# A change to a kernel

A Trainium2 kernel in raw Bass. Each change is traced through the code before it is run; then its result is given, and at the end why.

## The inputs

From the reference program:

~~~python
D_MODEL = 1024
BATCH = 1
SEQ = 1024
DEPTH = 1
DEC_BATCH = 8
DEC_SEQ = 4
PAST_LEN = 512
PAGE_SIZE = 128
HEAD_DIM = 64
MIX_W = D_MODEL
RW_W = MIX_W // 2
ATT_W = MIX_W - RW_W
RW_HEADS = RW_W // HEAD_DIM
ATT_HEADS = ATT_W // HEAD_DIM
IDX_HEADS = 4
IDX_DIM = 64
MAX_TOPK = 256
Q_BLOCK = 128
W_LORA = 64
A_LORA = 64
G_LORA = 128
GN_EPS = 64e-5
LN_EPS = 1e-5
D_FF = 11 * D_MODEL // 4
CONV_W = 3
NUM_BUCKETS = 32
MAX_DISTANCE = 128
DEEPNORM_ALPHA = (2 * DEPTH) ** 0.25
DEEPNORM_BETA = (8 * DEPTH) ** -0.25
SHIFT_COLS = 3 * RW_W + W_LORA + A_LORA + G_LORA
ATT_COLS = 3 * ATT_W + IDX_HEADS * IDX_DIM + IDX_DIM + IDX_HEADS
IN_COLS = SHIFT_COLS + ATT_COLS
kernel_name = 'rwkv7_dsa_hybrid_step'
~~~

The reference program's inputs, by name, type and shape:

~~~text
x_prompt: float32 [1, 1024, 1024]
x_sample: float32 [8, 4, 1024]
cache_k: float32 [1, 40, 128, 8, 64]
cache_v: float32 [1, 40, 128, 8, 64]
cache_kidx: float32 [1, 40, 128, 64]
page_table: int32 [8, 4]
state_wkv: float32 [1, 8, 8, 64, 64]
state_shift: float32 [1, 8, 1, 1792]
state_conv: float32 [1, 8, 2, 2816]
rel_bias: float32 [32, 8]
w_in: float32 [1, 1024, 3652]
shift_mu: float32 [1, 1792]
rw_w0: float32 [1, 512]
rw_w_up: float32 [1, 64, 512]
rw_a0: float32 [1, 512]
rw_a_up: float32 [1, 64, 512]
rw_g_up: float32 [1, 128, 512]
rw_k_k: float32 [1, 512]
rw_k_a: float32 [1, 512]
rw_r_k: float32 [1, 8, 64]
rw_gn_g: float32 [1, 512]
rw_gn_b: float32 [1, 512]
w_out: float32 [1, 1024, 1024]
ln1_g: float32 [1, 1024]
ln1_b: float32 [1, 1024]
ffn_w_up: float32 [1, 1024, 5632]
ffn_conv_w: float32 [1, 3, 2816]
ffn_conv_b: float32 [1, 2816]
ffn_w_down: float32 [1, 2816, 1024]
ln2_g: float32 [1, 1024]
ln2_b: float32 [1, 1024]
~~~

## The kernel

This version passes the check below. Parts that the changes do not touch are left out, as marked.

~~~python
import math
from contextlib import ExitStack
import numpy as np
import concourse.bass as bass
from concourse import mybir
F32 = mybir.dt.float32
F16 = mybir.dt.float16
I32 = mybir.dt.int32
U32 = mybir.dt.uint32
ALU = mybir.AluOpType
ACT = mybir.ActivationFunctionType
AX = mybir.AxisListType
# ... lines 13 to 41 left out
DC = math.exp(-0.5)
# ... lines 43 to 78 left out
FIRST_ITEM = {12: (("derive", 0),), 22: (("place", 0), ("lmix", 0)), 23: (("lmix", 1), ("lshift", 0)),
              24: (("lshift", 1), ("ltanh", 0), ("scale", 0, 0)), 25: (("ltanh", 1), ("scale", 0, 1), ("shift", 0, 0)),
              26: (("square", 0), ("scale", 0, 2), ("shift", 0, 1)), 27: (("ss", 0), ("ln", 0), ("shift", 0, 2)),
              28: (("norm", 0), ("gate", 0)), 29: (("scan", 0), ("exp", 0, 0), ("exp", 0, 1)), 30: (("km", 0), ("fin", 0, 0)),
              31: (("fin", 0, 1), ("fin", 0, 2))}
# ... lines 84 to 104 left out
            steps.append(("mx", u - 1))
        if u + 1 < n:
            steps.append(("ex", u + 1))
        for step in FIRST_ITEM.get(u, ()):
            steps.append(("rw", step))
    return steps
WI_STEP = (0, 1)
def plan_banks():
    b = Banks()
    b.last_of_slab = {}
    def cols(slab, halves=(0, 1), by=("act", "act")):
        for m in halves:
            for n in range(3):
                b.add(("col", slab, m, n), by[m])
        b.last_of_slab[slab] = len(b.by) - 1
    def token_rows(slab, by, first=1, ahead=None, amid=lambda: None):
        for t in range(first if ahead is None else ahead):
            b.add(("row", slab, t), by)
        b.add(("part", slab), by)
        b.add(("row", slab, first), by)
        amid()
        for t in (TQ, *range(first + 1, TQ)):
            b.add(("row", slab, t), by)
        b.last_of_slab[slab] = len(b.by) - 1
    for h in range(H):
        b.add(("bias", h), BIAS_BY[h % 2])
    cols(SL_QI)
    cols(SL_KI, (0,))
    for n, (j, k0) in enumerate(INDEX_BLOCKS):
        for h in range(IH):
            b.add(("index", j, k0, h), "act")
            if (n, h) == WI_STEP:
                b.add(("wi", 0), "act")
        if n in BIAS_STEPS:
            b.add(BIAS_STEPS[n], "act")
    for k in range(2):
        b.add(("sindex", k), "act")
    b.add(("row", SL_V, 0), "act")
    token_rows(SL_V, "act", 1, 0, lambda: [b.add(("sisum", k), "dve") for k in range(2)])
    token_rows(SL_V + 1, "act")
    for s in range(SL_Q, SL_RW + 6):
        cols(s)
    cols(SL_RW + 6, (0,))
    for kind, u in att_order():
        if kind == "col":
            b.add(("col", SL_RW + 6, 1, u), "act")
            b.last_of_slab[SL_RW + 6] = len(b.by) - 1
            continue
        if kind == "rw":
            rw_step_banks(b, *u)
            continue
        if kind[0] == "s":
            sample_banks(b, kind, u)
            continue
        j, hp = UNITS[u]
        if kind == "lg":
            for q in range(1 if j < 4 else 2):
                for h in (2 * hp, 2 * hp + 1):
                    b.add(("lg", j, h, q), "dve")
        if kind == "pt":
            for h in (2 * hp, 2 * hp + 1):
                for q in range(len(blocks4(j))):
                    b.add(("pt", j, h, q), pt_by(j, h, q))
        if kind == "av":
            b.add(("av", j, hp), "dve")
    rw_banks(b)
    late_banks(b, cols, token_rows)
    return b
def sample_banks(b, kind, g):
    if kind == "slogits":
        for k in (1, 0):
            b.add(("slg", g, k), "dve")
    if kind == "sprobs":
        for k in range(2):
            b.add(("spt", g, k), "act")
    if kind == "svalues":
        b.add(("sav", g), "act")
    if kind == "sheads":
        b.add(("sat", g), "act")
NI = 2 * HP
# ... lines 185 to 196 stand in the diff
             (2, "tl", 3): ("zx",), (2, "sm", 1): ("zwt",), (2, "am"): ("zws",), (2, "xi"): ("zy",), (2, "bv"): ("zst",), (2, "lp", 1): ("zcen",),
             (3, "bo"): ("zout",), (2, "gh"): ("zvar",), (2, "exp", 0): ("zrstd",), (3, "lx", 3): ("zfo",), (3, "tl", 1): ("zmxl",)}
RW_DRAIN = (
    ("lp", "b", 3), ("ch", "c", 1), ("rstd", "d"), ("ch", "c", 2), ("lx", "b", 3), ("ch", "c", 3), ("lp", "b", 4), ("ch", "c", 4), ("zg", "d"),
    ("fo", "d", 0), ("fo", "d", 1), ("fo", "d", 2), ("ch", "c", 5), ("lx", "b", 4), ("ch", "c", 6), ("lp", "b", 5), ("mxl", "d"), ("y", "c"),
    ("ch", "c", 7), ("lx", "b", 5), ("cen", "c"), ("wz", "b"), ("var", "c"), ("gh", "b"), ("ry", "b"), ("ch", "b", 0), ("rstd", "c"),
    ("ch", "b", 1), ("split", "", 0), ("ch", "b", 2), ("ch", "b", 3), ("ch", "b", 4), ("ch", "b", 5), ("ch", "b", 6), ("fo", "c", 0), ("fo", "c", 1),
    ("y", "b"), ("split", "", 1), ("zg", "c"), ("fo", "c", 2), ("cen", "b"), ("mxl", "c"), ("ch", "b", 7), ("out", "b", 0), ("var", "b"),
    ("out", "b", 1), ("rstd", "b"), ("zg", "b"), ("out", "b", 2), ("out", "b", 3), ("out", "b", 4), ("fo", "b", 0), ("fo", "b", 1),
    ("fo", "b", 2), ("mxl", "b"))
def rw_order():
    steps = []
    for k in range(1, NI + 1):
        items = {"p": k, "a": k - 1, "b": k - 2, "c": k - 3, "d": k - 4}
        for kind, who, *x in RW_PERIOD:
            if who == "z0":
                if k == 1:
                    steps.append((kind, 0))
                continue
            first = k == 1 and who == "a" and kind in ("fin", "norm", "exp", "km")
            if not 0 <= items[who] < NI or first:
                continue
            steps.append((kind, items[who], *x))
            steps += [(name, 0) for name in RW_SAMPLE.get((k, kind, *x), ())]
    first = [n for n, step in enumerate(RW_PERIOD) if step == RW_DRAIN[0]][0]
    items = {"a": NI, "b": NI - 1, "c": NI - 2, "d": NI - 3}
    for kind, who, *x in RW_PERIOD[:first]:
        if who in ("b", "c", "d"):
            steps.append((kind, items[who], *x))
    for kind, who, *x in RW_DRAIN:
        steps.append((kind, *x) if kind == "split" else (kind, items[who], *x))
    return steps
RW_BANKS = {
    "gate": (("zw", "act"), ("za", "act")), "ss": (("ss", "dve"),), "bo": (("bo", "dve"),), "bv": (("bv", "act"),),
    "am": (("am", 0, "act"), ("am", 1, "act")), "wz": (("wz", 0, "act"), ("wz", 1, "act")),
    "gh": (("gr", 0, "dve"), ("gr", 1, "dve"), ("h", 0, "dve"), ("h", 1, "dve")),
    "ry": (("y0", 0, "act"), ("y0", 1, "act")),
    "y": (("y", "dve"),), "cen": (("cen", "act"),), "var": (("var", "act"),), "zg": (("zg", "dve"),),
    "zgate": (("zzw", "dve"), ("zza", "dve"), ("zzg", "act")), "zsquare": (("zss", "dve"),), "zbo": (("zbo", "dve"),),
    "ztl": (("ztl", "act"),), "zsm": (("zsm", "dve"), ("zam", "dve")), "za2": (("za2", "act"), ("zbv", "act")),
    "zx": (("zx", "dve"),), "zwt": (("zwt", 0, "act"), ("zwt", 1, "act"), ("zz", "act")),
    "zws": (("zws", 0, "dve"), ("zws", 1, "dve")), "zy": (("zys", "act"), ("zyu", 0, "dve"), ("zyu", 1, "dve")),
    "zload": tuple(("zload", c, "act") for c in range(HP)), "zout": tuple(("zout", c, "act") for c in range(HP)),
    "zst": tuple(("zst", c, "dve") for c in range(HP)), "zcen": (("zcen", "act"),), "zvar": (("zvar", "act"),)}
def rw_step_banks(b, kind, i, *x):
    for name, *y, by in RW_BANKS.get(kind, ()):
        b.add((name, i, *y), by)
    if kind == "ch":
        b.add(("ch", i, *x), "dve")
    if kind == "tl":
        b.add(("tl", i, *x), "act")
    if kind == "sm":
        for h in range(2):
            b.add(("sm", i, *x, h), "dve")
    if kind == "lp":
        for m in range(2):
            b.add(("p", i, *x, m), "act")
        b.add(("t", i, *x), "act")
    if kind == "lx":
        for e in range(2):
            b.add(("x", i, *x, e), "dve")
def rw_banks(b):
    for step in rw_order():
        rw_step_banks(b, *step)
def ln1_order():
    steps = []
    for t in range(TQ + 1 + 2):
        if t == TQ - 2:
            steps.append(("part", t))
        if t <= TQ:
            steps.append(("row", t))
        if t >= 2:
            steps.append(("t1", t - 2))
        if t == TQ:
            steps += [("up", (0, 0)), ("up", (1, 0))]
        if t == TQ + 1:
            steps += [("up", (0, 1)), ("up", (1, 1))]
    return steps
UP_EARLY = 2
UP_PLAIN = 3
TH2, TC = TOK // 2, TOK // 4
HKEEP, HSPILL = 8, 11
UP_PRODUCTS = (("a", "x11"), ("d", "t3"), ("c", "t1"), ("b", "t2"), ("a", "x21"), ("d", "t4"), ("c", "x22"))
UP_GROUPS = ((0, 2), (2, 4), (4, 6), (6, 7))
UP_BANKS = (("b", "dve"), ("a", "act"), ("d", "dve"), ("c", "dve"))
# ... lines 282 to 361 left out
    before, upto = j < t, j <= t
# ... lines 363 to 380 left out
def step_kernel(nc, i, o):
    ctx = ExitStack()
    with ctx:
# ... lines 384 to 405 left out
        MXH = [halves(MX0 + q * half, KT // 2, TOK) for q in range(2)]
        MXL = [halves(MX0 + q * half + half // 2, KT // 2, TOK) for q in range(2)]
# ... lines 408 to 546 left out
        def emptied(eng, name):
            n = plan.number(name)
            eng.wait_ge(freed[plan.by[n]], plan.nth[n])
# ... lines 550 to 727 left out
        SM = [words(a, 8, 4, C) for a in SETS]
        TL = [words(a + 2048, 4, 3, P) for a in SETS]
        AM = [words(a + 3584, 8, C) for a in SETS]
        AL = [[words(a + 4096 + 512 * n, 8, C) for n in range(2)] for a in SETS]
        WZ = [words(a + 4096, 8, P) for a in SETS]
# ... lines 733 to 794 left out
        def rw_sync(sp, load_slab):
# ... lines 796 to 807 left out
            for n in range(2, NI):
                sp.wait_ge(shifted, 3 * n)
                rw_raw_dma(sp, n)
                if n == 3:
                    emptied(sp, ("zout", 0, HP - 1))
# ... lines 813 to 821 left out
                if n >= 5 and n % 2 == 1:
                    c = (n - 5) // 2
                    emptied(sp, ("ch", 2 * c + 1, 7))
                    sp.dma_start(o["wkv_p"][c], ST[:, 2 * TQ, :]).then_inc(wkv_out, 16)
            sp.wait_ge(p_done, NI)
            emptied(sp, ("bo", NI - 1))
# ... lines 828 to 835 left out
            for c in range(2, HP):
                emptied(sp, ("ch", 2 * c + 1, 7))
                sp.dma_start(o["wkv_p"][c], ST[:, 2 * TQ, :]).then_inc(wkv_out, 16)
        def rw_tensor(pe, mm, out_halves):
            low = {"zw": (BOTH[0], 0, WAUP), "za": (BOTH[1], 0, WAUP), "zg": (slice(0, P), 1, GUP)}
# ... lines 841 to 853 left out
            def ss(i):
# ... lines 855 to 857 left out
                channel_sums("ss", i, ONES2, TM)
            def bo(i):
                pe.wait_ge(rk_ready, i + 1)
                channel_sums("bo", i, ONES2, TM)
            def tl(i, blk):
                if blk == 0:
                    pe.wait_ge(p_done, i + 1)
                b = open_bank(pe, ("tl", i, blk))
# ... lines 866 to 868 left out
            def score_products(i, bp):
                bs = [open_bank(pe, ("sm", i, bp, h)) for h in range(2)]
# ... lines 871 to 889 left out
            def bv(i):
                sm, tlq = SM[i % 2], TL[i % 2]
                if i == 0:
                    pe.wait_ge(rconsts_in, 16)
                emptied(pe, ("tl", i, 3))
                emptied(pe, ("sm", i, 1, 1))
                b = open_bank(pe, ("bv", i))
                for n, (k, h) in enumerate(units):
                    for s in BOTH:
                        last = mm(b[s, D * n:D * n + D], sm[s, n, 2, :], tlq[s, k, 0, D * h:D * h + D], True, True)
# ... lines 900 to 936 left out
            def wz(i):
                x, kb = XI[i % 2], KB[i % 2]
                emptied(pe, ("bv", i))
# ... lines 940 to 951 left out
            def gh(i):
# ... lines 953 to 974 left out
            def ry(i):
                w, t, sm = WZ[i % 2], TL[i % 2], SM[i % 2]
                bs = [open_bank(pe, ("y0", i, m)) for m in range(2)]
                for k in range(4):
                    for h in range(2):
                        for m in range(2):
                            mm(bs[m][BOTH[h], C * k:C * k + C], t[BOTH[m], k, 0, D * h:D * h + D], sm[BOTH[m], 4 * h + k, 3, :],
                               True, False)
                    for h in range(2):
                        for m in range(2):
                            last = mm(bs[m][BOTH[h], C * k:C * k + C], w[BOTH[m], 4 * h + k, D:P], sm[BOTH[m], 4 * h + k, 1, :],
# ... lines 986 to 988 left out
            def ch(i, n):
# ... lines 990 to 993 left out
                else:
                    emptied(pe, ("ch", i, n - 1) if n else ("ch", i - 1, 7))
                b = open_bank(pe, ("ch", i, n))
# ... lines 997 to 999 left out
            def y(i):
                emptied(pe, ("gr", i, 1))
                emptied(pe, ("ch", i, 6))
# ... lines 1003 to 1014 left out
            def zg(i):
                low_rank(i, "zg")
# ... lines 1017 to 1021 left out
            def zgate(_):
                pe.wait_ge(gup_in, 16)
                for name in ("zw", "za", "zg"):
# ... lines 1025 to 1032 left out
            def zbo(_):
                pe.wait_ge(zrk_ready, 1)
                channel_sums("zbo", 0, ONES2, flat(ZSQ), P)
            def ztl(_):
                pe.wait_ge(zp_done, 1)
                b = open_bank(pe, ("ztl", 0))
# ... lines 1039 to 1043 left out
            def zsm(_):
                b = open_bank(pe, ("zsm", 0))
# ... lines 1046 to 1056 left out
            def za2(_):
                emptied(pe, ("ztl", 0))
                emptied(pe, ("zam", 0))
                b = open_bank(pe, ("za2", 0))
# ... lines 1061 to 1090 left out
            def zload(_):
                pe.wait_ge(s_in, 16 * 4 * HP)
                for c in range(HP):
                    b = open_bank(pe, ("zload", 0, c))
# ... lines 1095 to 1097 left out
            def zout(_):
                pe.wait_ge(zs_done, 1)
                for c in range(HP):
                    b = open_bank(pe, ("zout", 0, c))
                    for n in range(NB // 2):
                        last = nc.tensor.transpose(b[:, P * n:P * n + P], SZ[:, c, P * n:P * n + P], IDN)
                    last.then_inc(filled, 1)
            def zws(_):
                emptied(pe, ("zload", 0, HP - 1))
                emptied(pe, ("zwt", 0, 1))
                for e in range(2):
                    b = open_bank(pe, ("zws", 0, e))
                    for h4 in range(4):
                        s = BOTH[h4 % 2]
                        last = mm(b[rows_of(h4), :], ZWT[s, e, h4 // 2, :], SZ[s, pair_of(e, h4), :], True, True)
                    last.then_inc(filled, 1)
            def zy(_):
                b = open_bank(pe, ("zys", 0))
                for c in range(HP):
                    for n in range(NB):
                        for s in BOTH:
                            last = mm(b[s, NS * c + NT * n:NS * c + NT * n + NT], SZ[s, c, D * n:D * n + D],
                                      ZKR[s, c, 1, NT * n:NT * n + NT], True, True)
                last.then_inc(filled, 1)
                pe.wait_ge(zu_ready, 2)
                bs = [open_bank(pe, ("zyu", 0, q)) for q in range(2)]
                for e, h4 in heads:
                    r = rows_of(h4)
                    mm(bs[h4 // 2][BOTH[h4 % 2], NS * e:NS * e + NS], ZTL[r, e, 0, :], ZSM[r, e, 3, :], e == 0, False)
                for e in range(2):
                    for n in range(NB):
                        for h4 in range(4):
                            r = rows_of(h4)
                            last = mm(bs[h4 // 2][BOTH[h4 % 2], NS * e + NT * n:NS * e + NT * n + NT], ZUE[r, e, D * n:D * n + D],
                                      ZSM[r, e, 1, NT * n:NT * n + NT], False, e == 1 and n == NB - 1)
                            if (e, n) == (1, NB - 1) and h4 % 2 == 1:
                                last.then_inc(filled, 1)
            def zst(_):
                pe.wait_ge(zv_ready, 2)
                for c in range(HP):
                    e = c // 2
                    b = open_bank(pe, ("zst", 0, c))
                    for h in range(2):
                        r = rows_of(2 * (c % 2) + h)
                        mm(b[BOTH[h], :], ZTL[r, e, 1, :], ZUE[r, e, :], True, False)
                    for h in range(2):
                        r = rows_of(2 * (c % 2) + h)
                        last = mm(b[BOTH[h], :], ZTL[r, e, 2, :], ZVE[r, e, :], False, True)
                    last.then_inc(filled, 1)
            def zcen(_):
                pe.wait_ge(zy_ready, 1)
                channel_sums("zcen", 0, CEN, flat(ZY), P)
            def zvar(_):
                emptied(pe, ("zcen", 0))
                channel_sums("zvar", 0, ONES2, flat(ZSQ), P)
            steps = {"gate": gate, "ss": ss, "bo": bo, "tl": tl, "sm": score_products, "am": am, "bv": bv, "lp": level_products,
                     "lx": level_update, "wz": wz, "gh": gh, "ry": ry, "ch": ch, "y": y, "cen": cen, "var": var, "zg": zg, "out": out,
                     "zgate": zgate, "zsquare": zsquare, "zbo": zbo, "ztl": ztl, "zsm": zsm, "za2": za2, "zx": zx, "zwt": zwt,
                     "zws": zws, "zy": zy, "zst": zst, "zcen": zcen, "zvar": zvar, "zload": zload, "zout": zout}
            def step(kind, *at):
                if kind in steps:
                    steps[kind](*at)
            return step
        def rw_scalar(act, link, split):
            def lmix(n):
                if n == 0:
                    act.wait_ge(rawl_in, 64)
                    act.wait_ge(derived_ready, 1)
                    act.wait_ge(state_placed, 1)
                act.activation(LOR[:, n, :], RAWL[:, n, 1:UC + 1], ACT.Copy, scale=OMMU[:, 12 + n:13 + n]).then_inc(lor_scaled, 1)
            def ltanh(n):
                act.wait_ge(lor_shifted, n + 1)
                if n == 0:
                    act.activation(LOR[0:D, 0, :], LOR[0:D, 0, :], ACT.Tanh).then_inc(lor_ready, 1)
                else:
                    act.activation(LOR[:, 1, :], LOR[:, 1, :], ACT.Tanh, scale=0.5).then_inc(lor_tanh, 1)
            def scale(i, n):
                c = i // 2
                dst, slot, tile = ((KS, 1, 4 + c), (RS, 0, c), (VS, 2, 8 + c))[n]
                if n == 0:
                    act.wait_ge(raw_in, 48 * (i + 1))
                    if i:
# ... lines 1180 to 1185 stand in the diff
                b = wait_job(act, ("zw", i))
                act.activation(SG, b[:, :], ACT.Tanh, bias=W0H[:, c], scale=0.5).then_inc(freed["act"], 1)
                b = wait_job(act, ("za", i))
                act.activation(THA, b[:, :], ACT.Tanh, bias=A0H[:, c], scale=0.5).then_inc(freed["act"], 1)
                emptied(act, ("zw", i))
                act.activation(SG, SG, ACT.Copy, bias=0.5, scale=0.5).then_inc(gates_ready, 1)
            def square(i):
                act.wait_ge(shifted, 3 * i + 1)
                if i:
                    act.wait_ge(filled, plan.number(("bo", i - 1)) + 1)
                act.activation(TM, KS, ACT.Square, scale=KKP[:, i // 2:i // 2 + 1]).then_inc(sq_ready, 1)
            def exp(i, n):
                if n == 0:
                    act.wait_ge(ll_ready, i + 1)
                    ll = LL.rearrange("p (n t) -> p n t", t=C)
                    act.activation(EX[:, :, 1:C + 1], ll, ACT.Exp, scale=-DC)
                if n == 1:
                    act.activation(E2, LL, ACT.Exp, scale=DC).then_inc(exp_ready, 1)
            def ln(i):
                emptied(act, ("ss", i))
                link(act.activation(TM2, TM2, ACT.Ln))
            def norm(i):
                act.activation(TM2, TM2, ACT.Exp, scale=-0.5).then_inc(norm_ready, 1)
            def tl(i, blk):
                if (i, blk) == (0, 0):
                    act.wait_ge(heads_lo, len(UNITS))
                if (i, blk) == (1, 0):
                    act.wait_ge(zp_done, 1)
                b = wait_job(act, ("tl", i, blk))
                act.activation(KB[i % 2][:, blk:8:4, 0, :], b[:, 0:P].rearrange("p (h i) -> p h i", h=2), ACT.Copy)
                act.activation(flat(TL[i % 2][:, blk, :, :]), b[:, P:512], ACT.Copy).then_inc(freed["act"], 1)
            def am(i):
                for h in range(2):
                    b = wait_job(act, ("am", i, h))
                    act.activation(flat(AM[i % 2][:, 4 * h:4 * h + 4, :]), b[:, 0:4 * C], ACT.Copy).then_inc(freed["act"], 1)
            def bv(i):
                b = wait_job(act, ("bv", i))
                act.activation(KB[i % 2][:, :, 1, :], b.rearrange("p (u i) -> p u i", i=D), ACT.Copy).then_inc(freed["act"], 1)
            def level_products(i, l):
                for m in range(2):
                    b = wait_job(act, ("p", i, l, m))
                    act.activation(flat(PP[i % 2][:, m, :, :]), b[:, 0:4 * 32], ACT.Copy).then_inc(freed["act"], 1)
                b = wait_job(act, ("t", i, l))
                act.activation(TI[i % 2].rearrange("p a b c -> p (a b c)"), b[:, :], ACT.Copy).then_inc(freed["act"], 1)
            def wz(i):
                for q in range(2):
                    b = wait_job(act, ("wz", i, q))
                    act.activation(flat(WZ[i % 2][:, 4 * q:4 * q + 4, :]), b[:, :], ACT.Copy, scale=-1.0).then_inc(freed["act"], 1)
            def ry(i):
                if i:
                    emptied(act, ("y", i - 1))
                for m in range(2):
                    b = wait_job(act, ("y0", i, m))
                    act.activation(Y0[:, :, m, :], b[:, 0:4 * C].rearrange("p (k t) -> p k t", t=C), ACT.Copy).then_inc(freed["act"], 1)
            def cen(i):
                if i:
                    emptied(act, ("zg", i - 1))
                b = wait_job(act, ("cen", i))
                act.activation(NORM[i][1], b[:, :], ACT.Square)
                act.activation(NORM[i][2], b[:, :], ACT.Copy).then_inc(freed["act"], 1)
            def var(i):
                b = wait_job(act, ("var", i))
                act.activation(NORM[i][3], b[:, :], ACT.Ln, bias=GNEPS, scale=1.0 / D).then_inc(freed["act"], 1)
            def rstd(i):
                emptied(act, ("var", i))
                act.activation(NORM[i][3], NORM[i][3], ACT.Exp, scale=-0.5).then_inc(rstd_ready, 1)
            def fo(i, n):
                if n < 2:
                    return
                emptied(act, ("zg", i))
                act.activation(MXH[0][:, i // 2, HT * (i % 2):HT * (i % 2) + HT], NORM[i][4], ACT.Copy, scale=XS).then_inc(fo_hi, 1)
            def zgate(_):
                emptied(act, ("zza", 0))
                link(act.activation(ZA, ZA, ACT.Tanh, scale=0.5))
                act.activation(ZA, ZA, ACT.Copy, bias=0.5, scale=0.5).then_inc(zg_ready, 1)
                b = wait_job(act, ("zzg", 0))
                act.activation(flat(ZGG), b[:, 0:P], ACT.Copy).then_inc(freed["act"], 1)
            def zexp(_):
                act.wait_ge(zll_ready, 1)
                act.activation(ZE1, ZLL, ACT.Exp, scale=-DC)
# ... lines 1266 to 1273 left out
            def ztl(_):
                b = wait_job(act, ("ztl", 0))
# ... lines 1276 to 1278 left out
            def za2(_):
                b = wait_job(act, ("za2", 0))
# ... lines 1281 to 1290 left out
            def zload(_):
                for c in range(HP):
                    b = wait_job(act, ("zload", 0, c))
                    act.activation(SZ[:, c, :], b[:, :], ACT.Copy).then_inc(freed["act"], 1)
            def zout(_):
                for c in range(HP):
                    b = wait_job(act, ("zout", 0, c))
# ... lines 1298 to 1305 left out
            def zvar(_):
                b = wait_job(act, ("zvar", 0))
                act.activation(flat(ZRS), b[:, 0:P], ACT.Ln, bias=GNEPS, scale=1.0 / D).then_inc(freed["act"], 1)
            def zrstd(_):
                emptied(act, ("zvar", 0))
                act.activation(ZRS, ZRS, ACT.Exp, scale=-0.5).then_inc(zr_ready, 1)
            def zfo(_):
                act.wait_ge(zfo_ready, 1)
                act.activation(MXH[0][:, :, T:TOK], ZFO, ACT.Copy, scale=XS).then_inc(zfo_hi, 1)
            steps = {"lmix": lmix, "ltanh": ltanh, "scale": scale, "gate": gate, "square": square, "exp": exp, "ln": ln, "norm": norm, "tl": tl, "am": am, "bv": bv,
                     "lp": level_products, "wz": wz, "ry": ry, "cen": cen, "var": var, "rstd": rstd, "fo": fo,
                     "zgate": zgate, "zexp": zexp, "zln": zln, "split": wsplit, "ztl": ztl, "za2": za2, "zwt": zwt,
                     "zy": zy, "zcen": zcen, "zvar": zvar, "zrstd": zrstd, "zfo": zfo, "zload": zload, "zout": zout}
# ... lines 1319 to 1322 left out
        def rw_vector(dve, link):
# ... lines 1324 to 1349 left out
            def shift(i, n):
# ... lines 1351 to 1356 left out
            def ss(i):
                b = wait_job(dve, ("ss", i))
# ... lines 1359 to 1369 left out
            def bon(i):
                b = wait_job(dve, ("bo", i))
                dve.tensor_tensor(BON[:, i % 3, :], b[:, :], VS, ALU.mult).then_inc(freed["dve"], 1)
            def fin(i, n):
# ... lines 1374 to 1392 left out
            def score_products(i, bp):
                if (i, bp) == (0, 0):
                    dve.wait_ge(masks_in, 16)
                for h in range(2):
                    b = wait_job(dve, ("sm", i, bp, h))
# ... lines 1398 to 1400 left out
            def xi(i):
# ... lines 1402 to 1404 left out
                emptied(dve, ("sm", i, 1, 1))
# ... lines 1406 to 1415 left out
            def gh(i):
# ... lines 1417 to 1423 left out
                if i:
                    emptied(dve, ("ch", i - 1, 7))
# ... lines 1426 to 1431 left out
            def ch(i, n):
# ... lines 1433 to 1437 left out
                b = wait_job(dve, ("ch", i, n))
                dve.scalar_tensor_tensor(ST[:, 8 * g + n + 1, :], b[:, 0:D], DCC[:, c, 8 * g + n:8 * g + n + 1], HD3[:, n, :], ALU.mult,
                                         ALU.add).then_inc(freed["dve"], 1)
            def y(i):
                emptied(dve, ("y0", i, 1))
                if i == 0:
                    emptied(dve, ("zout", 0, HP - 1))
                b = wait_job(dve, ("y", i))
                dve.tensor_tensor(NORM[i][0], b[:, :], Y0.rearrange("p a b c -> p (a b c)"), ALU.add).then_inc(freed["dve"], 1)
            def fo(i, n):
# ... lines 1448 to 1454 left out
                if n == 2:
                    b = wait_job(dve, ("zg", i))
                    dve.scalar_tensor_tensor(FO, FO, GNB[:, c], b[:, :], ALU.add, ALU.mult).then_inc(freed["dve"], 1)
            def mxl(i):
# ... lines 1459 to 1466 left out
            def zshift(_):
# ... lines 1468 to 1476 left out
            def zgate(_):
# ... lines 1478 to 1496 left out
            def zbo(_):
                b = wait_job(dve, ("zbo", 0))
                dve.tensor_tensor(ZBON, b[:, 0:P].rearrange("p (c t) -> p c t", t=NS), VZ, ALU.mult).then_inc(freed["dve"], 1)
            def zfin(_):
# ... lines 1501 to 1507 left out
            def zsm(_):
                b = wait_job(dve, ("zsm", 0))
# ... lines 1510 to 1513 left out
                emptied(dve, ("zsm", 0))
# ... lines 1515 to 1544 left out
            def zfo(_):
# ... lines 1546 to 1551 left out
            def zmxl(_):
# ... lines 1553 to 1555 left out
            steps = {"derive": derive, "place": place, "lshift": lshift, "ltanh": ltanh, "shift": shift, "ss": ss, "scan": scan, "km": km, "bon": bon, "fin": fin, "sm": score_products, "xi": xi,
                     "lx": level_update, "gh": gh, "ch": ch, "y": y, "fo": fo, "mxl": mxl, "zshift": zshift, "zgate": zgate,
                     "zscan": zscan, "zsquare": zsquare, "zkm": zkm, "zbo": zbo, "zfin": zfin, "zsm": zsm, "zx": zx, "zws": zws, "zy": zy, "zst": zst,
                     "zfo": zfo, "zmxl": zmxl}
# ... lines 1560 to 1563 left out
        def rw_gpsimd(pool, split):
# ... lines 1565 to 1583 left out
            def zwt(_):
                emptied(pool, ("ztl", 0))
                pool.wait_ge(filled, plan.number(("zload", 0, HP - 1)) + 1)
                for e in range(2):
                    pool.tensor_tensor(per_entry(ZVE[:, e, :]), bc(ZTL[:, e, 0, :], NB), bcl(BSEL, D), ALU.mult).then_inc(zv_ready, 1)
            steps = {"am": am, "lp": level_products, "split": wsplit, "zwt": zwt}
# ... lines 1590 to 1635 left out
        def late_sync(sp, load_slab):
            emptied(sp, ("ch", NI - 1, 7))
# ... lines 1638 to 1676 left out
        def late_tensor(pe, mm, rows, cols, sample_part, sample_sum, token_rows, out_halves):
            pe.wait_ge(mx_ready, 1)
            mxl, mxh = (lambda k: MXL[k // 4][:, k % 4]), (lambda k: MXH[k // 4][:, k % 4])
            out_halves(SL_OUT, range(0, 4), range(OUT_EARLY))
            token_rows(SL_OUT, mxl, mxh, PARTO[:, 0, :], OUT_EARLY)
            rows(SL_OUT + 1, mxl, mxh, ts=(0,))
            token_rows(SL_OUT + 1, mxl, mxh, PARTO[:, 1, :])
            for kind, t in ln1_order():
                if kind == "part":
                    sample_part(SL_OUT + 2, mxl, mxh)
                    sample_part(SL_OUT + 3, mxl, mxh)
# ... lines 1688 to 1696 left out
                if kind == "row":
                    rows(SL_OUT + 2, mxl, mxh, ts=(t,))
                    rows(SL_OUT + 3, mxl, mxh, ts=(t,))
# ... lines 1700 to 2896 left out
~~~

## The check

Each version is built for the chip and then run in the instruction-level simulator with its race detector on. The run must end, and the outputs must be finite and agree with the reference within bounds. A version can fail by a data race, a semaphore race, a deadlock, NaN or inf, wrong values, a read of memory that it has not written, or a refusal by the build. The simulator fills memory that was never written with NaN and refuses most reads of bytes that still belong to an earlier tile.

## Change 1, to the kernel above

~~~diff
--- before.py
+++ after.py
@@ -185,12 +185,11 @@
 HT = T // 2
 RW_PERIOD = (
     ("exp", "a", 1), ("lp", "b", 3), ("norm", "a"), ("km", "a"), ("ch", "c", 1), ("rstd", "d"), ("lx", "b", 3), ("fin", "a", 0),
-    ("ch", "c", 2), ("lp", "b", 4), ("zg", "d"), ("bo", "a"), ("fin", "a", 1), ("fin", "a", 2),
-    ("fo", "d", 0), ("fo", "d", 1), ("fo", "d", 2), ("bon", "a"), ("scale", "p", 0), ("ch", "c", 3),
-    ("tl", "a", 0), ("tl", "a", 1), ("lx", "b", 4), ("shift", "p", 0), ("mxl", "d"), ("scale", "p", 1), ("ch", "c", 4), ("tl", "a", 2),
-    ("tl", "a", 3), ("lp", "b", 5), ("shift", "p", 1), ("sm", "a", 0), ("ch", "c", 5), ("zshift", "z0"), ("sm", "a", 1), ("lx", "b", 5),
+    ("ch", "c", 2), ("lp", "b", 4), ("fin", "a", 1), ("fin", "a", 2), ("scale", "p", 0), ("ch", "c", 3),
+    ("tl", "a", 0), ("tl", "a", 1), ("lx", "b", 4), ("shift", "p", 0), ("scale", "p", 1), ("ch", "c", 4), ("tl", "a", 2),
+    ("tl", "a", 3), ("bo", "a"), ("zg", "d"), ("lp", "b", 5), ("shift", "p", 1), ("fo", "d", 0), ("fo", "d", 1), ("bon", "a"), ("fo", "d", 2), ("sm", "a", 0), ("ch", "c", 5), ("zshift", "z0"), ("sm", "a", 1), ("lx", "b", 5),
     ("am", "a"), ("scale", "p", 2), ("shift", "p", 2), ("gate", "p"), ("ch", "c", 6), ("wz", "b"), ("xi", "a"), ("square", "p"),
-    ("zgate", "z0"), ("bv", "a"), ("y", "c"), ("ch", "c", 7), ("lp", "a", 1), ("ss", "p"),
+    ("zgate", "z0"), ("bv", "a"), ("mxl", "d"), ("y", "c"), ("ch", "c", 7), ("lp", "a", 1), ("ss", "p"),
     ("ln", "p"), ("cen", "c"), ("lx", "a", 1), ("zscan", "z0"), ("scan", "p"), ("gh", "b"), ("var", "c"),
     ("lp", "a", 2), ("zsquare", "z0"), ("zln", "z0"), ("exp", "p", 0), ("ry", "b"), ("ch", "b", 0), ("lx", "a", 2), ("zkm", "z0"))
 RW_SAMPLE = {(2, "lp", 3): ("zexp", "zbo"), (2, "lx", 3): ("zfin",), (2, "bo"): ("ztl",), (2, "bon"): ("zsm",), (2, "fin", 2): ("zload",), (2, "tl", 1): ("za2",),
@@ -1180,6 +1179,7 @@
                         act.wait_ge(p_done, i)
                 if n == 2 and i:
                     act.wait_ge(filled, plan.number(("tl", i - 1, 3)) + 1)
+                    emptied(act, ("bo", i - 1))
                 act.activation(dst, RAW[:, slot, 1:HT + 1], ACT.Copy, scale=OMMU[:, tile:tile + 1]).then_inc(scaled, 1)
             def gate(i):
                 c = slice(i // 2, i // 2 + 1)
~~~

### Trace

1. The diff, hunk by hunk.
   - Hunk 1 reorders `RW_PERIOD`. `bo a` and `zg d` move from before `fin a 1` to after `tl a 3`. `fo d 0..2` and `bon a` move from before `scale p 0` to after `shift p 1`. `mxl d` moves to after `bv a`. This touches TM, VS, BON, FO, NORM, MXL and the banks `bo` and `zg`. The `RW_SAMPLE` line in the same hunk is unchanged context.
   - Hunk 2 adds `emptied(act, ("bo", i - 1))` in `scale` for n == 2, a wait on `freed["dve"]` before VS is rewritten.

2. Hunk 2: VS. `bon(i)` reads it in `dve.tensor_tensor(BON[:, i % 3, :], b[:, :], VS, ALU.mult).then_inc(freed["dve"], 1)`. ScalarE rewrites VS in `scale(i, 2)`. For i = 1 the new wait needs the drain of `bo 0`. On the new k = 1 list, `bo 0` and `bon 0` stand before `scale 1 2`, so each queue reaches them first. Can that wait circle back? `bo 0` on PE follows `tl 0 0..3`, whose ScalarE drains also stand before `scale 1 2`. Its other wait, `rk_ready`, has left-out increments. No printed line makes a cycle here, and the VS overwrite is closed by the wait.

3. Hunk 1: TM. `bo` reads TM on PE, and `square(i)` rewrites TM. `square` keeps `act.wait_ge(filled, plan.number(("bo", i - 1)) + 1)`. In the period `square p` stands after `bo a` in both orders. The number is taken from the plan, which is rebuilt from `rw_order()`, so the count follows the move. This closes.

4. Hunk 1: `zg`, `fo`, `mxl`. `zg d` still precedes `fo d 2`, which drains it on DVE, and ScalarE's `fo` waits `emptied(act, ("zg", i))`. `cen(i)` waits `emptied(act, ("zg", i - 1))`, and `zg d` stands before `cen c`. The bodies of DVE `fo` and `mxl` are left out, so their FO hazards cannot be settled from print.

5. The moved names are also keys of sample work: `steps += [(name, 0) for name in RW_SAMPLE.get((k, kind, *x), ())]`. At k = 2 the relevant keys are `(2, "bo"): ("ztl",)`, `(2, "bon"): ("zsm",)`, `(2, "fin", 2): ("zload",)`, `(2, "tl", 1): ("za2",)`. Does the reordering change the order of these four?
   - Before: `bo 1`, ztl; `fin 1 1`; `fin 1 2`, zload; `bon 1`, zsm; `tl 1 0`; `tl 1 1`, za2.
   - After: `fin 1 2`, zload; `scale 2 0`; `ch`; `tl 1 0`; `tl 1 1`, za2; `tl 1 2`; `tl 1 3`; `bo 1`, ztl; then `bon 1`, zsm.
   So za2 has moved ahead of both ztl and zsm.

6. What does za2 require on PE? Its first lines are `emptied(pe, ("ztl", 0))` and `emptied(pe, ("zam", 0))`. The first becomes `eng.wait_ge(freed[plan.by[n]], plan.nth[n])`, with `RW_BANKS` giving `"ztl": (("ztl", "act"),)`. The plan uses the new order, so ztl's place among the act-drained jobs is after `za2`, `zbv`, `tl 1 2` and `tl 1 3`. `freed["act"]` must therefore count drains of all those jobs.

7. Can ScalarE supply them? After draining `tl 1 1`, its list has za2, which begins `b = wait_job(act, ("za2", 0))`. That bank is filled by PE's za2, which sits behind the wait of step 6. Job ztl is filled by PE's `ztl(_)`, issued later on the same PE stream. PE waits for the drain of ztl, and the fill of ztl waits behind PE's wait. Could another engine raise `freed["act"]`? Step 6's count includes ScalarE's drains of za2 and ztl themselves, in ScalarE's issue order. No printed increment bypasses that.

8. The second wait has the same fault independently. `"zsm": (("zsm", "dve"), ("zam", "dve"))` is filled by PE's `zsm(_)`, now at `bon 1`, after za2. DVE cannot free zam before PE has filled it. Either wait alone is enough.

9. Does the k = 2 step really run? Item a = 1 lies in `0 <= 1 < NI`, and the `first` filter applies only at k == 1. `steps` on PE holds both `"ztl"` and `"za2"`. Sample keys such as `(3, "bo"): ("zout",)`, `(3, "tl", 1): ("zmxl",)` and `(2, "sm", 1): ("zwt",)` lie beyond the stall or keep their place after it.

10. Ranking. Certain on every schedule is PE stopping at za2 of period k = 2, with ScalarE, then DVE and the rest waiting behind it. The unprinted FO and NORM hazards of step 4 are only possible, and the printed VS and TM hazards are closed. The forecast is a deadlock: the run does not end.

Verdict before the run: it deadlocks (chance of passing: 3 in 100).

### Result

The version deadlocked.

~~~text
DeadlockException: Deadlock detected!
simulate(): machine quiescent with 20 timeline(s) still parked — deadlock:
  core 0 I-1150: parked on SemWait { wait: SyncWait { sync_type: semaphore, id: 176, ant_name: Some("shifted"), wait_mode: sem_ge_imm, wait_value: Some(9), wait_reg: None }, receive_overhead_ns: 0 }
  core 0 I-18063: parked on SemWait { wait: SyncWait { sync_type: semaphore, id: 119, ant_name: Some("filled"), wait_mode: sem_ge_imm, wait_value: Some(442), wait_reg: None }, receive_overhead_ns: 8 }
  core 0 I-21359: parked on SemWait { wait: SyncWait { sync_type: semaphore, id: 119, ant_name: Some("filled"), wait_mode: sem_ge_imm, wait_value: Some(444), wait_reg: None }, receive_overhead_ns: 7 }
[cut]
~~~

## Trying a fix

Steps 5 to 8 found it: `za2` overtakes `ztl` and `zsm`. That likely parks PE, leaving `filled` short of 442 and 444 and the `shifted` wait at 9. Sample keys must follow old slots, not moved names; `(3, "bo")` drifted too and is rekeyed likewise.

~~~diff
--- before.py
+++ after.py
@@ -193,7 +193,7 @@
     ("ln", "p"), ("cen", "c"), ("lx", "a", 1), ("zscan", "z0"), ("scan", "p"), ("gh", "b"), ("var", "c"),
     ("lp", "a", 2), ("zsquare", "z0"), ("zln", "z0"), ("exp", "p", 0), ("ry", "b"), ("ch", "b", 0), ("lx", "a", 2), ("zkm", "z0"))
-RW_SAMPLE = {(2, "lp", 3): ("zexp", "zbo"), (2, "lx", 3): ("zfin",), (2, "bo"): ("ztl",), (2, "bon"): ("zsm",), (2, "fin", 2): ("zload",), (2, "tl", 1): ("za2",),
+RW_SAMPLE = {(2, "lp", 3): ("zexp", "zbo"), (2, "lx", 3): ("zfin",), (2, "lp", 4): ("ztl",), (2, "fin", 2): ("zload", "zsm"), (2, "tl", 1): ("za2",),
              (2, "tl", 3): ("zx",), (2, "sm", 1): ("zwt",), (2, "am"): ("zws",), (2, "xi"): ("zy",), (2, "bv"): ("zst",), (2, "lp", 1): ("zcen",),
-             (3, "bo"): ("zout",), (2, "gh"): ("zvar",), (2, "exp", 0): ("zrstd",), (3, "lx", 3): ("zfo",), (3, "tl", 1): ("zmxl",)}
+             (3, "lp", 4): ("zout",), (2, "gh"): ("zvar",), (2, "exp", 0): ("zrstd",), (3, "lx", 3): ("zfo",), (3, "tl", 1): ("zmxl",)}
 RW_DRAIN = (
     ("lp", "b", 3), ("ch", "c", 1), ("rstd", "d"), ("ch", "c", 2), ("lx", "b", 3), ("ch", "c", 3), ("lp", "b", 4), ("ch", "c", 4), ("zg", "d"),
~~~

The sample order becomes `ztl`, `zload`, `zsm`, `za2` again, so both waits in `za2` name earlier work. `zsm` and `zam` precede `bo` in the bank plan and in the DVE drains, and `bon` still drains `bo` before `fo` 2 drains `zg`, so the counts agree. The remaining risk is a hidden reuse of TM, FO or a sample buffer in left-out bodies, now that `bo` and `mxl` run later. That risk is moderate. Chance of passing: 77 in 100.

The patched version passed the check.

The run bears out that putting `ztl` and `zsm` back before `za2` removes the deadlock (`zload` stood before it in the failing version too); the patched version was not run on a chip. It cures the fault, keeps the moved period and the VS wait, and adds no wait. The rekeyed `("zout",)` was not tested alone, so its need is not proven. The try's sentence that sample keys must follow old slots is too strict: a keyed step may move without this deadlock as long as what its waits need still comes before it and the steps that wait for it still come after it. The first try's link to `filled` and `shifted` was a guess, marked as likely, at where PE stands.

## Why change 1 failed

The rule comes from the code: a step that waits for a bank's drain must stand behind the step that fills the bank on the same PE queue. `rw_order()` hangs sample steps on the names of period steps. Before the change, `bo` and `bon` stood ahead of `("tl", "a", 1)`, and that place alone protected `za2`. A chip would hang too (not run): the Trainium skill's page on debugging hangs names unsatisfiable semaphore waits as a cause.

The trace in hindsight. The forecast was right, and by the real cause. Steps 5 to 7 decided it, and step 8's zam wait is a second form of the same fault; the patched version has neither. One detail of step 5 is false: its new order shows a `ch` after `scale 2 0`, but at k = 2 item c is -1 and `rw_order()` skips it, which does not touch the argument. Step 5's list also leaves out zx, which `(2, "tl", 3)` placed before ztl, behind the stall. Step 2 left `rk_ready` open and step 4 the bodies of `fo` and `mxl`, all on left-out lines. The pass of the patched version, which keeps the moved period and the VS wait, shows that the simulator met no fault there. Step 7's claim that nothing else raises `freed["act"]` rests on printed increments only.

To carry over. When steps of a schedule are moved and other work is keyed to their names, rebuild the merged order and check each keyed step's waits against the fills that must precede it on the same queue.
